# A change to a kernel

A Trainium2 kernel in raw Bass. Each change is traced through the code before it is run; then its result is given, and at the end why.

## The inputs

From the reference program:

~~~python
D_MODEL = 1024
BATCH = 1
SEQ = 2048
DEPTH = 1
HEAD_DIM = 64
ROPE_THETA = 10000.0
RMS_EPS = 1e-6
NEG_INF = -1e30
DIL_PAIRS = ((128, 1), (512, 4), (2048, 16))
DIL_HEADS = 4
DIL_TOTAL_HEADS = len(DIL_PAIRS) * DIL_HEADS
DIL_W = DIL_TOTAL_HEADS * HEAD_DIM
DIL_BLOCK = 64
SWA_Q_HEADS = 8
SWA_KV_HEADS = 2
SWA_WINDOW = 128
SWA_BLOCK = 128
SWA_QW = SWA_Q_HEADS * HEAD_DIM
SWA_KVW = SWA_KV_HEADS * HEAD_DIM
N_BRANCHES = 2
IN_SPLITS = tuple(int(v) for v in np.cumsum([DIL_W, DIL_W, DIL_W, SWA_QW, SWA_KVW, SWA_KVW, D_MODEL]))
IN_WIDTH = 3 * DIL_W + SWA_QW + 2 * SWA_KVW + N_BRANCHES * D_MODEL
MOE_GROUPS = 4
EXPERTS_PER_GROUP = 8
N_EXPERTS = MOE_GROUPS * EXPERTS_PER_GROUP
TOP_K = 2
D_EXPERT = 512
MOE_BLOCK = 128
N_MOD = 6
kernel_name = 'hybrid_dilated_swa_hmoe_adaln_encoder'
_drawn_inputs = setup_inputs
def setup_inputs(seed: int = 0) -> dict:
    key = jax.random.key(seed)
    ks = jax.random.split(key, 20)
    f32 = jnp.float32
    nrm = lambda k, shape, fan: jax.random.normal(k, shape, f32) * (fan ** -0.5)
    L, D = DEPTH, D_MODEL
    return {
        'x': jax.random.normal(ks[0], (BATCH, SEQ, D), f32),
        'c': jax.random.normal(ks[1], (BATCH, D), f32),
        'positions': jnp.broadcast_to(jnp.arange(SEQ, dtype=jnp.int32), (BATCH, SEQ)),
        'w_ada': nrm(ks[2], (L, D, N_MOD * D), D),
        'b_ada': 0.02 * jax.random.normal(ks[3], (L, N_MOD * D), f32),
        'g_mix': 1.0 + 0.05 * jax.random.normal(ks[4], (L, D), f32),
        'w_in': nrm(ks[5], (L, D, IN_WIDTH), D),
        'sink_logits': jax.random.normal(ks[6], (L, SWA_Q_HEADS), f32),
        'w_branch_a': nrm(ks[7], (L, DIL_HEADS * HEAD_DIM, D), DIL_HEADS * HEAD_DIM),
        'w_branch_b': nrm(ks[8], (L, SWA_QW, D), SWA_QW),
        'w_out': nrm(ks[9], (L, D, D), D),
        'g_ffn': 1.0 + 0.05 * jax.random.normal(ks[10], (L, D), f32),
        'w_group': nrm(ks[11], (L, D, MOE_GROUPS), D),
        'b_group': 0.01 * jax.random.normal(ks[12], (L, MOE_GROUPS), f32),
        'w_route': nrm(ks[13], (L, D, N_EXPERTS), D),
        'b_route': 0.01 * jax.random.normal(ks[14], (L, N_EXPERTS), f32),
        'w_expert_gate': nrm(ks[15], (L, N_EXPERTS, D, D_EXPERT), D),
        'w_expert_up': nrm(ks[16], (L, N_EXPERTS, D, D_EXPERT), D),
        'w_expert_down': nrm(ks[17], (L, N_EXPERTS, D_EXPERT, D), D_EXPERT),
        'g_final': 1.0 + 0.05 * jax.random.normal(ks[18], (D,), f32),
    }
def setup_inputs(seed=0):
    import zlib
    import numpy as np
    out = dict(_drawn_inputs(seed))
    spreads = {}
    factors = {'sink_logits': 8.0, 'b_group': 3.189, 'b_route': 3.824}
    for name, (base, spread) in spreads.items():
        noise = np.random.default_rng([zlib.crc32(name.encode()), seed]).standard_normal(out[name].shape)
        drawn = base * np.exp(spread * noise) if base else spread * noise
        out[name] = __import__('jax').numpy.asarray(drawn.astype(out[name].dtype))
    for name, factor in factors.items():
        out[name] = (out[name] * factor).astype(out[name].dtype)
    return out
~~~

## The kernel

This version passes the check below. Parts that the changes do not touch are left out, as marked.

~~~python
import numpy as np
import concourse.bass as bass
from concourse import mybir
from contextlib import ExitStack
F32 = mybir.dt.float32
F32R = mybir.dt.float32r
BF16 = mybir.dt.bfloat16
F16 = mybir.dt.float16
I32 = mybir.dt.int32
ALU = mybir.AluOpType
ACT = mybir.ActivationFunctionType
AX = mybir.AxisListType
ds = bass.ds
P = 128
SEQ = 2048
D = 1024
KD = D // P
TT = SEQ // P
HD = 64
HALF = HD // 2
# ... lines 21 to 23 left out
SCALE = HD ** -0.5
EPS = 1e-6
# ... lines 26 to 28 left out
E = 32
GROUPS = 4
PER_GROUP = E // GROUPS
DE = 512
KE = DE // P
BLK = 128
MAX_BLOCKS = SEQ * 2 // BLK + E
CHUNK = 512
PAD_ROWS = P
ROUND = 4
ROUNDS = SEQ // P // ROUND
FIRST_MOD = 4
LAG = ROUND + 1
# ... lines 42 to 50 stand in the diff
PASSES = 8
# ... lines 52 to 56 left out
STAT = HD + 2
OUT_K = 6
GATE_COLS = KD * 2 * P + OUT_K * P
CHUNKS = SEQ // CHUNK
TILES = CHUNK // P
NJOBS = 6
def wait(eng, sem, n):
    if not (isinstance(n, int) and n <= 0):
        eng.wait_ge(sem, n)
class Chain:
    def __init__(self, eng, sem):
        self.eng, self.sem, self.n = eng, sem, 0
# ... lines 69 to 72 left out
    def join(self):
        wait(self.eng, self.sem, self.n)
def two_pi_parts():
    rest, parts = 2 * np.pi, []
    for bits in (8, 10, 24):
        scale = 2.0 ** (bits - 1 - np.floor(np.log2(rest)))
# ... lines 79 to 84 left out
def body(nc, A, out, ctx):
# ... lines 86 to 94 left out
    class Plan:
        def __init__(self, at):
            self.at = at
        def __call__(self, name, shape, dt=F32):
            size = int(np.prod(shape[1:])) * {F32: 4, F32R: 4, I32: 4, BF16: 2, F16: 2}[dt]
            t = nc.alloc_sbuf_tensor_at("sb_" + name, shape, dt, offset=self.at)
            self.at += (size + 31) // 32 * 32
            return t
    base = nc.sbuf_base
    base = (base + 31) // 32 * 32
# ... lines 105 to 110 stand in the diff
    hT = keep("hT", [P, KD, SEQ])
    after_hT = keep.at
# ... lines 113 to 116 left out
    cos_t = top("cos_t", [P, 3 * TT, HALF])
    sin_t = top("sin_t", [P, 3 * TT, HALF])
# ... lines 119 to 125 left out
    ang, turn = sin_t, cos_t
    m2 = Plan(after_hT)
# ... lines 128 to 133 stand in the diff
    kT_dil = m2("kT_dil", [P, SEQ + 2 * HD])
    v_dil = m2("v_dil", [P, TT + 1, P])
    kT_swa_at = m2.at
# ... lines 137 to 150 left out
    late_sum = [m2(f"late_sum{c}", [P, CHUNK]) for c in range(2)]
    late_row = m2("late_row", [1, CHUNK])
    assert m2.at <= top_start, (m2.at, top_start)
    in_swa = Plan(kT_swa_at + P * 4)
    late_bias = in_swa("late_bias", [1, CHUNK])
# ... lines 156 to 172 stand in the diff
    x_hi = [m4(f"x_hi{c}", [P, KD, CHUNK], F32R) for c in range(2)]
# ... lines 174 to 206 left out
    x_in = [m5(f"x_in{c}", [P, D]) for c in range(2)]
# ... lines 208 to 277 left out
    acc = m9("acc", [P, 2 * ROUND, D])
# ... lines 279 to 288 left out
    bank = [ctx.enter_context(nc.psum_tensor(f"bank{i}", [P, 512], F32)) for i in range(3)]
    S_ps = ctx.enter_context(nc.psum_tensor("S_ps", [P, 2, 512], F32))
    E_ps = ctx.enter_context(nc.psum_tensor("E_ps", [P, 2, 512], F32))
    O_ps = ctx.enter_context(nc.psum_tensor("O_ps", [P, 512], F32))
    PS = [bank[0], bank[1], bank[2], S_ps[:, 0, :], S_ps[:, 1, :], E_ps[:, 0, :], E_ps[:, 1, :], O_ps]
    sems = {}
    def sem(name):
        if name not in sems:
            sems[name] = ctx.enter_context(nc.semaphore(name))
        return sems[name]
# ... lines 299 to 301 left out
    block = ctx.enter_context(nc.Block())
# ... lines 303 to 324 left out
    def ring_count(e, j):
        first = 2 if j % RING >= 2 * RING - KD else 1
# ... lines 327 to 332 stand in the diff
        if isinstance(T, int) and T - after >= KD - 1 and (T - after) % KD == KD - 1 and (T - after) // KD < LATE_CHUNKS:
            return (T - after) // KD
        return None
# ... lines 336 to 359 left out
        for T in range(STEPS, STEPS + 3):
# ... lines 361 to 363 left out
    JOBS = ([(0, "b", k) for k in range(4)], [(u, "a", k) for k in range(2) for u in range(2)], [(1, "b", k) for k in range(4)],
# ... lines 365 to 367 left out
    JOB_STEP = 2
# ... lines 369 to 374 left out
    def _(sp):
        xv = A["x"].rearrange("a (t p) n -> p (a t) n", p=P)
        wq = A["w_qkv"].rearrange("n (k p) m -> p n k m", p=P)
# ... lines 378 to 389 stand in the diff
            sp.dma_start(late_w[m % 2][:].rearrange("p (a n) -> p a n", a=1), wv[:, k:k + 1, j * CHUNK:(j + 1) * CHUNK]).then_inc(sem(f"late_in{m % 2}"), 16)
        def late_offsets_in(i):
            wait(sp, sem("late_rows"), i)
            j = FIRST_MOD + i
            sp.dma_start(late_bias[:], A["b_ada"][0:1, j * CHUNK:(j + 1) * CHUNK]).then_inc(sem("g_in"), 16)
            if j // 2 == 4:
                sp.dma_start(late_gain[:], A["g_ffn"][0:1, (j % 2) * CHUNK:(j % 2 + 1) * CHUNK]).then_inc(sem("g_in"), 16)
        def late_out(i):
            sp.wait_ge(sem("late_rows"), i + 1)
            j = FIRST_MOD + i
            sp.dma_start(rows_d[j // 2:j // 2 + 1, (j % 2) * CHUNK:(j % 2 + 1) * CHUNK], late_row[:]).then_inc(sem("rows_out"), 16)
# ... lines 401 to 404 left out
            sp.dma_start(w_raw[c][:].rearrange("p (a b m) -> p a b m", a=1, b=1), wq[:, ds(n // TT, 1), ds(t // 2, 1), c * PIECE:(c + 1) * PIECE]).then_inc(sem(f"w_in{c}"), 16)
# ... lines 406 to 429 stand in the diff
            if late_piece(T) is not None and T + 1 < LATE:
                late_in(T + 1)
            if late_piece(T) is not None and T % KD == KD // 2:
# ... lines 433 to 435 left out
            if g is not None:
                S = T - 3
                s, t = (S // TT) % 2, tile_of(S)
                tok = first_token(g, t)
                for u in units(g):
                    sp.wait_ge(sem("o_done"), unit(g, S, u) + 1)
                    if g < 3:
                        d = dilation(g)
                        dst = o_dil[g:g + 1, ds(tok, P, step=d), ds(s * (2 * STAT), 2 * STAT)]
                        src = o_row[1 - c][u][:].rearrange("p h m -> p (h m)")
                        dst = dst.rearrange("a p m -> (a p) m")
                    else:
                        dst = o_swa[ds(tok, P), ds(s * 256 + u * 128, 128)].rearrange("p (h m) -> p h m", h=2)
                        src = o_row[1 - c][u][:, :, 0:HD]
# ... lines 450 to 534 left out
                sp.wait_ge(sem("gu_lo_ready"), k - RING + 1)
# ... lines 536 to 539 left out
                    sp.wait_ge(sem("gu_lo_ready"), KD * (e + 1) + j - RING + 1)
                elif isinstance(e, int) and e == 0:
                    sp.wait_ge(sem("gu_lo_ready"), KD - RING + j + 1)
                elif j < RING - KE:
                    sp.wait_ge(sem("gu_lo_ready"), KD * e + RING + j + 1)
                else:
                    sp.wait_ge(sem("dn_lo_ready"), KE * e - RING + j + 1)
# ... lines 547 to 554 left out
            sp.wait_ge(sem("dn_lo_ready"), KE * (E - 2) + k + 1)
            dn_piece(E - 1, k, (KD + k) % RING)
        sp.wait_ge(sem("dn_lo_ready"), KE * E)
        for t, row in ((gt2b, rows_d[5:6, :]), (gfb, A["g_final"].rearrange("(a n) -> a n", a=1))):
# ... lines 559 to 593 left out
    @block.gpsimd
    def _(pool):
# ... lines 596 to 601 stand in the diff
        for k in range(HALF):
            last = nc.gpsimd.memset(invf[:, k:k + 1], float(inv_freq[k]))
# ... lines 604 to 630 left out
        def lower_first(i):
# ... lines 632 to 644 stand in the diff
        for t, lo, hi in ((kT_dil, 0, HD), (kT_dil, HD + SEQ, 2 * HD + SEQ), (kT_swa, 0, P), (kT_swa, P + SEQ, 2 * P + SEQ)):
            ch(nc.gpsimd.memset(t[:, lo:hi], 0.0))
        ch(nc.gpsimd.memset(v_dil[0:HD, 0, :], 0.0))
# ... lines 648 to 720 left out
    def _(act):
        act.wait_ge(sem("c_in"), 16)
        nc.scalar.activation(c_sil[:], c_col[:], ACT.Silu).then_inc(sem("c_silu"), 1)
        def raise_tile(T, c, g):
            tok = first_token(g, tile_of(T))
            nc.scalar.activation(h_hi[c][:], hT[:, :, ds(tok, P, step=dilation(g))], ACT.Copy).then_inc(sem("h_hi_ready"), 1)
        def raise_piece(T, c):
# ... lines 728 to 731 left out
            nc.scalar.activation(w_hi[:, ds(k, 1), c * PIECE:(c + 1) * PIECE], raw, ACT.Copy).then_inc(sem("w_hi_ready"), 1)
# ... lines 733 to 761 stand in the diff
            act.wait_ge(sem("proj_done"), T + 1)
            wait(act, sem("rot_done"), T)
            t = tile_of(T)
            src = bank[c]
# ... lines 766 to 773 left out
        def step(T, c, gs, loads):
# ... lines 775 to 779 left out
            def probs_T(u):
# ... lines 781 to 783 left out
                src = E_ps[:, 0, :] if g3 < 3 else E_ps[:, :, 0:384]
                if g3 < 3:
                    src = src.rearrange("p (h w) -> p h w", h=2)
                nc.scalar.activation(eT[:, :, 0:w], src, ACT.Copy).then_inc(sem("eT_ready"), 1)
            def exponentials(u):
# ... lines 789 to 791 left out
                row = o_row[c][u]
                for h in range(2):
                    last = nc.scalar.activation(e_sb[u][:, h, 0:w], e_sb[u][:, h, 0:w], ACT.Exp, bias=row[:, h, HD:HD + 1],
                                                scale=SCALE, accum_out=row[:, h, HD + 1:HD + 2])
# ... lines 796 to 852 left out
        for q in range(CHUNKS):
            more = q + 1 < CHUNKS
            for n in range(KD):
# ... lines 856 to 869 left out
                    raise_chunk(q + 1, n, (q + 1) % 2)
                act.wait_ge(sem("merged"), N + 1)
                act.dma_start(mT_d[:, n:n + 1, q * CHUNK:(q + 1) * CHUNK], mg[c][:].rearrange("p (a s) -> p a s", a=1)).then_inc(sem(f"mT_out{c}"), 16)
        def high_out(k):
            act.wait_ge(sem(f"slot_in{k % 4}"), 16 * (MOD_LOADS + k // 4 + 1))
            nc.scalar.activation(wo_hi[:, k, :], wo_raw[k % 4][:], ACT.Copy).then_inc(sem("wo_hi_ready"), 1)
        high_out(0)
        def high_tile(t, c, i):
            act.wait_ge(sem(f"m_in{c}"), 16 * (i + 1))
            wait(act, sem("y_done"), t - 1)
            nc.scalar.activation(m_hi[c][:], m_in[c][:], ACT.Copy).then_inc(sem("m_hi_ready"), 1)
        def norm_tile(t, c):
            act.wait_ge(sem("x1_ready"), t + 1)
            nc.scalar.activation(sq2[:], x1[c][:], ACT.Square, accum_out=st2[:, 0:1]).then_inc(sem("sumsq"), 1)
            act.wait_ge(sem("meansq"), ROUNDS + t + 1)
            nc.scalar.activation(st2[:, 2:3], st2[:, 1:2], ACT.Sqrt).then_inc(sem("rms"), 1)
        def evict_tile(t):
            act.wait_ge(sem("h2T_done"), t + 1)
            for j in range(2):
                last = nc.scalar.activation(h2T[:, 4 * j:4 * j + 4, :], PS[4 + j][:].rearrange("p (k s) -> p k s", k=4), ACT.Copy)
# ... lines 890 to 911 left out
            nc.scalar.activation(t[:], t[:], ACT.Exp).then_inc(sem("exponentials"), 1)
# ... lines 913 to 921 stand in the diff
            for k in range(KE):
                slot = (KD + k) % RING
                act.wait_ge(sem(f"ring_in{slot}"), ring_count(e, KD + k) - extra)
                nc.scalar.activation(dn_hi[:, k, :], w_in[slot][:], ACT.Copy).then_inc(sem("dn_hi_ready"), 1)
# ... lines 926 to 932 left out
        def rows_out(g):
            act.wait_ge(sem("down_done"), g + 1)
            act.wait_ge(sem("y_free"), g + 1)
# ... lines 936 to 946 stand in the diff
            nc.scalar.activation(h_hiT[:], PS[6][:].rearrange("p (k s) -> p k s", k=KE), ACT.Copy).then_inc(sem("hT_high"), 1)
# ... lines 948 to 950 left out
        act.sem_inc(sem("y_ready"), 1)
# ... lines 952 to 972 stand in the diff
            act.wait_ge(sem(f"slot_in{r}"), 16 * (MOD_LOADS + OUT_LOADS) + 32 * (q + 1))
            wait(act, sem(f"out_stored{r}"), 16 * q)
            act.sem_inc(sem("last_waits"), 1)
            w0 = pair_w[:, ds(t, 1), 0:1].rearrange("p a b -> p (a b)")
            nc.scalar.activation(acc_row(t), yp[r][:, 0, :], ACT.Copy, scale=w0).then_inc(sem("first_weighed"), 1)
        def roots(q):
            act.wait_ge(sem("meansq"), ROUNDS + TT + q + 1)
            nc.scalar.activation(rms3[:], ms3[:], ACT.Sqrt).then_inc(sem("rms"), 1)
        def last_round(q, more):
            for r in range(ROUND):
# ... lines 983 to 989 left out
                wait(act, sem("sumsq"), 2 * TT + t)
                act.wait_ge(sem("acc_ready"), t + 1)
                act.sem_inc(sem("last_waits"), 1)
                nc.scalar.activation(sq3[:], acc_row(t), ACT.Square, accum_out=ssq3[:, r:r + 1]).then_inc(sem("sumsq"), 1)
# ... lines 994 to 999 left out
    @block.vector
# ... lines 1001 to 1025 stand in the diff
        pf = pos_f[:].rearrange("p (t a) -> p t a", a=1).broadcast_to([P, 3 * TT, HALF])
# ... lines 1027 to 1048 stand in the diff
            row = tile_of(S) + (0 if g == 3 else TT * g)
            nh = 4 if g < 3 else 5
            dve.wait_ge(sem("proj_evicted"), S + 1)
            wait(dve, sem("qkT_done"), S)
# ... lines 1053 to 1062 left out
        def late_add(m):
            i, k = m // KD, m % KD
            dve.wait_ge(sem(f"late_in{m % 2}"), 16 * (m // 2 + 1))
            wait(dve, sem("late_added"), m)
            acc, w, by = late_sum[i % 2][:], late_w[m % 2][:], c_sil[:, k:k + 1]
            if k == 0:
                wait(dve, sem("late_mm"), i - 1)
                ins = nc.vector.tensor_scalar(acc, w, by, None, ALU.mult)
            else:
                ins = nc.vector.scalar_tensor_tensor(acc, w, by, acc, ALU.mult, ALU.add)
            ins.then_inc(sem("late_added"), 1)
        def late_take(i):
            j = FIRST_MOD + i
            dve.wait_ge(sem("late_mm"), i + 1)
            dve.wait_ge(sem("g_in"), 32 + 16 * (i + 1) + 16 * min(max(j - 7, 0), 2))
            wait(dve, sem("rows_out"), 16 * i)
            ins = nc.vector.tensor_tensor(late_row[:], PS[4][0:1, :], late_bias[:], ALU.add)
            if j // 2 == 4:
                link(ins)
                ins = nc.vector.scalar_tensor_tensor(late_row[:], late_row[:], 1.0, late_gain[:], ALU.add, ALU.mult)
            ins.then_inc(sem("late_rows"), 1)
        def step(T, c, gs, loads):
            g1, g2, g3 = gs[2], gs[3], gs[4]
            if g1 is not None:
                S = T - 1
# ... lines 1088 to 1098 left out
                else:
# ... lines 1100 to 1105 stand in the diff
                    n = unit(g2, S, u)
# ... lines 1107 to 1109 left out
                    if g2 < 3:
                        src = S_ps[:, 0, :].rearrange("p (h w) -> p h w", h=2)
                        mk = mask_dil
                    else:
                        src, mk = S_ps[:, :, 0:384], mask_swa
# ... lines 1115 to 1131 left out
                if g3 is not None and u in units(g3):
                    S = T - 3
                    n = unit(g3, S, u)
                    row = o_row[1 - c][u]
                    dve.wait_ge(sem("pv_done"), n + 1)
                    src = O_ps[:, 0:P].rearrange("p (h m) -> p h m", h=2)
                    if g3 < 3:
                        nc.vector.tensor_copy(row[:, :, 0:HD], src).then_inc(sem("o_done"), 1)
                    else:
# ... lines 1141 to 1143 left out
                        nc.vector.reciprocal(rden[:], rden[:]).then_inc(sem("den_step"), 1)
                        dve.wait_ge(sem("den_step"), 2 * (n - SWA_T0) + 2)
                        rb = rden[:].rearrange("p (h a) -> p h a", a=1).broadcast_to([P, 2, HD])
# ... lines 1147 to 1156 stand in the diff
            at = (slice(None), ds(k, 1), ds(q * CHUNK, CHUNK))
            nc.vector.tensor_tensor(hT_lo[at], hT[at], x_hi[cc][:, ds(k, 1), :].bitcast(F32), ALU.subtract).then_inc(sem("x_lo_ready"), 1)
        def merge_link(ins, n):
            ins.then_inc(sem("merge_step"), 1)
            dve.wait_ge(sem("merge_step"), n)
        def merge_tile(j):
            n = 8 * j
            rows = od[j % 2][:].rearrange("p g (h m) -> p g h m", m=STAT)
# ... lines 1165 to 1183 left out
        def lower_rows(q):
            for b in range(3):
                dve.wait_ge(sem("o_hi_ready"), 3 * q + b + 1)
                at = (slice(None), slice(2 * b, 2 * b + 2), slice(None))
# ... lines 1188 to 1223 left out
            dve.wait_ge(sem("sumsq"), 1 * TT + t + 1)
            nc.vector.tensor_scalar(st2[:, 1:2], st2[:, 0:1], 1.0 / D, EPS, ALU.mult, ALU.add).then_inc(sem("meansq"), 1)
            dve.wait_ge(sem("rms"), ROUNDS + t + 1)
            nc.vector.reciprocal(st2[:, 3:4], st2[:, 2:3]).then_inc(sem("rstd"), 1)
            dve.wait_ge(sem("rstd"), ROUNDS + t + 1)
# ... lines 1229 to 1318 left out
        dve.sem_inc(sem("tables_ready"), 1)
        def gate_up_low(e, k, slot, count):
# ... lines 1321 to 1328 stand in the diff
                dve.wait_ge(sem("dn_hi_ready"), KE * e + k + 1)
                nc.vector.tensor_tensor(dn_lo[:, k, :], w_in[(KD + k) % RING][:], dn_hi[:, k, :].bitcast(F32), ALU.subtract).then_inc(sem("dn_lo_ready"), 1)
        def rows_low(g):
            dve.wait_ge(sem("xT_high"), g + 1)
# ... lines 1333 to 1342 stand in the diff
            gate_up_low(0, k, (k + 2 * RING - KD) % RING, k + 1)
# ... lines 1344 to 1361 stand in the diff
            steps_done = [0]
            def link3(ins):
                steps_done[0] += 1
                ins.then_inc(sem("last_step"), 1)
                dve.wait_ge(sem("last_step"), 2 * t + steps_done[0])
            w1 = pair_w[:, ds(t, 1), 1:2].rearrange("p a b -> p (a b)")
            row = acc_row(t)
# ... lines 1369 to 1373 left out
            dve.wait_ge(sem("sumsq"), 2 * TT + ROUND * (q + 1))
            nc.vector.tensor_scalar(ms3[:], ssq3[:], 1.0 / D, EPS, ALU.mult, ALU.add).then_inc(sem("meansq"), 1)
        def inverse_roots(q):
            dve.wait_ge(sem("rms"), ROUNDS + TT + q + 1)
            nc.vector.reciprocal(rstd3[:], rms3[:]).then_inc(sem("rstd"), 1)
            dve.wait_ge(sem("rstd"), ROUNDS + TT + q + 1)
# ... lines 1380 to 1403 left out
    @block.tensor
# ... lines 1405 to 1434 stand in the diff
                for a, (x, w) in enumerate(((h_hi, w_hi), (h_hi, w_lo), (h_lo, w_hi))):
                    last = nc.tensor.matmul(bank[c][:, 0:PASS_COLS].rearrange("p (a m) -> p a m", a=1), x[c][:, k, :], w[:, ds(row + k, 1), :], start=(k == 0 and a == 0), stop=(k == KD - 1 and a == 2))
            if ks[-1] == KD - 1:
                last.then_inc(sem("proj_done"), 1)
        def step(T, c, gs, loads):
            g, g1, g2, g3 = gs[1], gs[2], gs[3], gs[4]
            if g is not None:
                pe.wait_ge(sem("h_lo_ready"), T + 1)
                pe.wait_ge(sem("w_lo_ready"), TT * (T // TT) + TT)
                wait(pe, sem("proj_evicted"), T - 1)
                project(T, c, g, (0, 1, 2, 3))
            if late_due(T, 2) is not None:
                i = late_due(T, 2)
                pe.wait_ge(sem("late_added"), KD * (i + 1))
                wait(pe, sem("late_rows"), i)
                nc.tensor.matmul(PS[4][0:1, :], ones_col[:], late_sum[i % 2][:], start=True, stop=True).then_inc(sem("late_mm"), 1)
            if g1 is not None:
                pe.wait_ge(sem("rot_done"), T)
                tb = bank[2]
                if g1 < 3:
                    nc.tensor.transpose(tb[:, 0:P], qk_rot[:, 0:P], ident[:])
# ... lines 1456 to 1464 left out
            for u in (0, 1):
# ... lines 1466 to 1473 left out
                if g2 is not None and u in units(g2):
                    S = T - 2
# ... lines 1476 to 1493 left out
                if g3 is not None and u in units(g3):
                    S = T - 3
# ... lines 1496 to 1619 left out
        def turn_rows(g):
            pe.wait_ge(sem("xg_in"), 16 * (g + 1))
            wait(pe, sem("xT_ready"), g)
            for k in range(KD):
                last = nc.tensor.transpose(PS[2 + k // 4][:, (k % 4) * P:(k % 4 + 1) * P], xg[:, k * P:(k + 1) * P], ident[:])
# ... lines 1625 to 1633 stand in the diff
                                                start=(k == 0 and a == 0), stop=(k == KD - 1 and a == 2))
# ... lines 1635 to 1643 stand in the diff
                                                start=(k == 0 and a == 0), stop=(k == KE - 1 and a == 2))
# ... lines 1645 to 1657 left out
        with pe.Fori(1, total - 1) as g:
            turn_rows(g + 1)
            e_was = expert(g - 1)
# ... lines 1661 to 1669 left out
def kernel(**inputs):
# ... lines 1671 to 1695 left out
    for n, v in laid.items():
        arrays[f"in_{n}"] = v = _np.ascontiguousarray(v)
        A[n] = nc.dram_tensor(f"in_{n}", v.shape, _mybir.dt.from_np(v.dtype), kind="ExternalInput").ap()
# ... lines 1699 to 1702 left out
~~~

## The check

Each version is built for the chip and then run in the instruction-level simulator with its race detector on. The run must end, and the outputs must be finite and agree with the reference within bounds. A version can fail by a data race, a semaphore race, a deadlock, NaN or inf, wrong values, a read of memory that it has not written, or a refusal by the build. The simulator fills memory that was never written with NaN and refuses most reads of bytes that still belong to an earlier tile.

## Change 1, to the kernel above

~~~diff
--- before.py
+++ after.py
@@ -42,9 +42,13 @@
 RING = 6
 PIECES = KD + KE
 assert PIECES == 2 * RING
+EARLY, LATER = range(KD // 2), range(KD // 2, KD)
 MOD_CHUNKS = N_MOD * D // CHUNK
 MOD_HALVES = 2 * FIRST_MOD
-MOD_LOADS = MOD_HALVES // 4
+WADA = 3
+MOD_LOADS = 0
+XBUF = 3
+POOL_ROWS = ((1, 3), (1, 3), (1, 3), (3,))
 LATE_CHUNKS = MOD_CHUNKS - FIRST_MOD
 LATE = LATE_CHUNKS * KD
 OUT_LOADS = KD // 4
@@ -105,6 +109,7 @@
     keep = Plan(base)
     ident = keep("ident", [P, P])
     ones_col = keep("ones_col", [P, 1])
+    eps_col = keep("eps_col", [P, 1])
     c_sil = keep("c_sil", [P, KD])
     A1 = keep("A1", [P, KD])
     B1 = keep("B1", [P, KD])
@@ -128,6 +133,7 @@
     w_raw = [m2(f"w_raw{c}", [P, PIECE]) for c in range(2)]
     w_hi = m2("w_hi", [P, 2 * KD, PASS_COLS], F32R)
     first_pass_end = m2.at + KD * PASS_COLS * 4
+    w_lo_at = m2.at
     w_lo = m2("w_lo", [P, 2 * KD, PASS_COLS], F32R)
     h_hi = [m2(f"h_hi{c}", [P, KD, P], F32R) for c in range(2)]
     h_lo = [m2(f"h_lo{c}", [P, KD, P], F32R) for c in range(2)]
@@ -156,17 +162,18 @@
     late_gain = in_swa("late_gain", [1, CHUNK])
     m0 = Plan(first_pass_end)
     w_first = m0("w_first", [P, KD, PASS_COLS])
+    wada = [m0(f"wada{r}", [P, KD // 2, CHUNK]) for r in range(WADA)]
     c_col = m0("c_col", [P, KD])
     bias_col = m0("bias_col", [P, 2 * KD])
     gain_col = m0("gain_col", [P, KD])
-    wada = [m0(f"wada{r}", [P, KD // 2, CHUNK]) for r in range(4)]
-    x_round = [m0(f"x_round{c}", [P, ROUND, D]) for c in range(2)]
-    xn = [m0(f"xn{c}", [P, D]) for c in range(2)]
-    sq1 = m0("sq1", [P, D])
-    ssq1 = m0("ssq1", [P, ROUND])
-    ms1 = m0("ms1", [P, ROUND])
-    rms1 = m0("rms1", [P, ROUND])
-    rstd1 = m0("rstd1", [P, ROUND])
+    x_round = [m0(f"x_round{c}", [P, ROUND, D]) for c in range(XBUF)]
+    ssq1 = m0("ssq1", [P, TT])
+    rms1 = m0("rms1", [P, TT])
+    rstd1 = m0("rstd1", [P, TT])
+    in_lo = Plan(w_lo_at)
+    sq1 = in_lo("sq1", [P, D])
+    mod_sum = [in_lo(f"mod_sum{c}", [P, CHUNK]) for c in range(2)]
+    assert in_lo.at <= first_pass_end
     assert m0.at <= top_start, (m0.at, top_start)
     m4 = Plan(after_hT)
     hT_lo = Plan(after_hT - KD * SEQ * 4)("hT_lo", [P, KD, SEQ], F32R)
@@ -327,6 +334,9 @@
         return 16 * (first + 2 * e + j // RING + 1)
     def group_of(T):
         return min(max(T, 0) // TILES_PER_GROUP, 3)
+    TURN_BANKS = 7
+    def turn_bank(n):
+        return PS[(0, 1, 3, 4, 5, 6, 7)[n % TURN_BANKS]][:]
     def late_piece(T):
         return T if isinstance(T, int) and 0 <= T < LATE else None
     def late_due(T, after):
@@ -378,12 +388,11 @@
         wv = A["w_ada"].rearrange("a (k p) n -> p (a k) n", p=P)
         def ada_half(n):
             j, h = n // 2, n % 2
-            wait(sp, sem("mod_mm"), n - 3)
-            sp.dma_start(wada[n % 4][:], wv[:, h * (KD // 2):(h + 1) * (KD // 2), j * CHUNK:(j + 1) * CHUNK]).then_inc(sem(f"slot_in{n % 4}"), 16)
+            wait(sp, sem("mod_added"), (KD // 2) * (n - WADA + 1))
+            sp.dma_start(wada[n % WADA][:], wv[:, h * (KD // 2):(h + 1) * (KD // 2), j * CHUNK:(j + 1) * CHUNK]).then_inc(sem(f"slot_in{n % WADA}"), 16)
         def x_in_round(q):
-            for r in range(2):
-                wait(sp, sem(f"xn_ready{r}"), ROUND // 2 * (q - 1))
-            sp.dma_start(x_round[q % 2][:], xv[:, ROUND * q:ROUND * (q + 1), :]).then_inc(sem(f"x_in{q % 2}"), 16)
+            wait(sp, sem("xT_done"), KD * (q - XBUF + 1))
+            sp.dma_start(x_round[q % XBUF][:], xv[:, ROUND * q:ROUND * (q + 1), :]).then_inc(sem(f"x_in{q % 2}"), 16)
         def late_in(m):
             wait(sp, sem("late_added"), m - 1)
             j, k = FIRST_MOD + m // KD, m % KD
@@ -406,24 +415,25 @@
         sp.dma_start(c_col[:], A["c"].rearrange("a (k p) -> p (a k)", p=P), allow_slow_non_contiguous=True).then_inc(sem("c_in"), 16)
         sp.dma_start(bias_col[:], A["b_ada"][0:1, 0:2 * D].rearrange("a (j p) -> p (a j)", p=P), allow_slow_non_contiguous=True).then_inc(sem("g_in"), 16)
         sp.dma_start(gain_col[:], A["g_mix"][0:1, :].rearrange("a (j p) -> p (a j)", p=P), allow_slow_non_contiguous=True).then_inc(sem("g_in"), 16)
-        x_in_round(0)
         pos = A["positions"]
         sp.dma_start(pos_i[:, 0:TT], pos.rearrange("a (t i) -> i (a t)", i=P), allow_slow_non_contiguous=True).then_inc(sem("pos_in"), 16)
         for r in range(4):
             sp.dma_start(pos_i[:, TT + 4 * r:TT + 4 * r + 4], pos.rearrange("a (b i r) -> r i (a b)", i=P, r=4)[r], allow_slow_non_contiguous=True).then_inc(sem("pos_in"), 16)
         sp.dma_start(pos_i[:, 2 * TT:3 * TT], pos.rearrange("a (i r) -> i (a r)", i=P)).then_inc(sem("pos_in"), 16)
         sp.dma_start(sink_bc[:], A["sink_logits"][0:1, :].broadcast_to([P, SWA_HEADS])).then_inc(sem("pos_in"), 16)
+        x_in_round(0)
+        x_in_round(1)
         for n in range(MOD_HALVES):
             ada_half(n)
-        x_in_round(1)
+        x_in_round(2)
+        x_in_round(3)
         for h in range(2):
             rows = slice(h * (KD // 2), (h + 1) * (KD // 2))
             sp.dma_start(w_first[:, rows, :].rearrange("p (a k) m -> p a k m", a=1), wq[:, 0:1, rows, :]).then_inc(sem(f"w_in{h}"), 16)
         for n in range(TT, TT + 2):
             piece(n, n % 2)
-        x_in_round(2)
-        x_in_round(3)
         sp.wait_ge(sem("h_all"), TT)
+        sp.wait_ge(sem("h_all_act"), TT)
         late_in(0)
         def step(T, c, gs, loads):
             g = gs[4]
@@ -596,6 +606,7 @@
         ch = Chain(pool, sem("pool_chain"))
         ch(nc.gpsimd.memset(ident[:], 0.0))
         ch(nc.gpsimd.memset(ones_col[:], 1.0))
+        ch(nc.gpsimd.memset(eps_col[:], EPS))
         ch.join()
         nc.gpsimd.affine_select(out=ident[:], in_=ident[:], compare_op=ALU.not_equal, fill=1.0, base=0,
                                 pattern=[[-1, P]], channel_multiplier=1).then_inc(sem("ident_ready"), 1)
@@ -632,13 +643,29 @@
             pool.wait_ge(sem("w_hi_ready"), 4 * (i + 1))
             rows = slice(2 * i, 2 * i + 2)
             nc.gpsimd.tensor_tensor(w_lo[:, rows, :], w_first[:, rows, :], w_hi[:, rows, :].bitcast(F32), ALU.subtract).then_inc(sem("w_lo_ready"), 4)
-        for t in range(1, TT, 2):
-            pool.wait_ge(sem("rstd"), t // ROUND + 1)
-            wait(pool, sem("xT_done"), t - 1)
-            nc.gpsimd.tensor_scalar(xn[1][:], x_round[t // ROUND % 2][:, t % ROUND, :], rstd1[:, t % ROUND:t % ROUND + 1], None, ALU.mult).then_inc(sem("xn_ready1"), 1)
-            if t >= TT // 2:
-                lower_first((t - TT // 2) // 2)
+        def scale_rows(q):
+            pool.wait_ge(sem("rstd"), q + 1)
+            for r in POOL_ROWS[q]:
+                row = x_round[q % XBUF][:, r, :]
+                nc.gpsimd.tensor_scalar(row, row, rstd1[:, ROUND * q + r:ROUND * q + r + 1], None, ALU.mult).then_inc(sem("xn_pool"), 1)
+        scale_rows(0)
+        pool.wait_ge(sem("turned"), 1)
+        lim = 3.1415925
+        nc.gpsimd.tensor_scalar(ang[:], ang[:], lim, -lim, ALU.min, ALU.max).then_inc(sem("reduced"), 1)
+        pool.wait_ge(sem("reduced"), 1)
+        ch(nc.gpsimd.tensor_scalar(turn[:], ang[:], -1.0, None, ALU.mult))
+        ch.join()
+        ch(nc.gpsimd.tensor_tensor(turn[:], turn[:], ang[:], ALU.min))
+        ch.join()
+        nc.gpsimd.tensor_scalar(turn[:], turn[:], float(np.pi / 2), None, ALU.add).then_inc(sem("reduced"), 1)
+        for q in range(1, ROUNDS):
+            scale_rows(q)
+        pool.wait_ge(sem("sumsq"), TT)
+        pool.wait_ge(sem("mod_mm"), FIRST_MOD)
+        for i in range(KD // 2):
+            lower_first(i)
         pool.wait_ge(sem("h_all"), TT)
+        pool.wait_ge(sem("h_all_act"), TT)
         lower_tile(0, 0, 0)
         for q in qst:
             ch(nc.gpsimd.memset(q[:], 0.0))
@@ -733,29 +760,47 @@
         def squares(q):
             act.wait_ge(sem(f"x_in{q % 2}"), 16 * (q // 2 + 1))
             for r in range(ROUND):
-                wait(act, sem("sumsq"), ROUND * q + r)
-                nc.scalar.activation(sq1[:], x_round[q % 2][:, r, :], ACT.Square, accum_out=ssq1[:, r:r + 1]).then_inc(sem("sumsq"), 1)
-            act.wait_ge(sem("meansq"), q + 1)
-            nc.scalar.activation(rms1[:], ms1[:], ACT.Sqrt).then_inc(sem("rms"), 1)
-        def scale_row(t):
-            act.wait_ge(sem("rstd"), t // ROUND + 1)
-            wait(act, sem("xT_done"), t - 1)
-            nc.scalar.activation(xn[0][:], x_round[t // ROUND % 2][:, t % ROUND, :], ACT.Copy, scale=rstd1[:, t % ROUND:t % ROUND + 1]).then_inc(sem("xn_ready0"), 1)
+                t = ROUND * q + r
+                wait(act, sem("sumsq"), t)
+                nc.scalar.activation(sq1[:], x_round[q % XBUF][:, r, :], ACT.Square, accum_out=ssq1[:, t:t + 1]).then_inc(sem("sumsq"), 1)
+            act.wait_ge(sem("sumsq"), ROUND * (q + 1))
+            at = slice(ROUND * q, ROUND * (q + 1))
+            nc.scalar.activation(rms1[:, at], ssq1[:, at], ACT.Sqrt, bias=eps_col[:, 0:1], scale=1.0 / D).then_inc(sem("rms"), 1)
+        def scale_rows(q):
+            act.wait_ge(sem("rstd"), q + 1)
+            for r in range(ROUND):
+                if r not in POOL_ROWS[q]:
+                    row = x_round[q % XBUF][:, r, :]
+                    nc.scalar.activation(row, row, ACT.Copy, scale=rstd1[:, ROUND * q + r:ROUND * q + r + 1]).then_inc(sem("xn_act"), 1)
+        def take_blocks(q):
+            act.wait_ge(sem("columns"), 1)
+            for k in range(1, KD, 2):
+                act.wait_ge(sem("xT_done"), KD * q + k + 1)
+                nc.scalar.activation(hT[:, k, q * CHUNK:(q + 1) * CHUNK], turn_bank(KD * q + k), ACT.Identity, bias=B1[:, k:k + 1], scale=A1[:, k:k + 1]).then_inc(sem("h_all_act"), 1)
         def raise_first(i):
             act.wait_ge(sem(f"w_in{i // 2}"), 16)
             rows = slice(2 * i, 2 * i + 2)
             nc.scalar.activation(w_hi[:, rows, :], w_first[:, rows, :], ACT.Copy).then_inc(sem("w_hi_ready"), 4)
-        for q in range(ROUNDS):
-            squares(q)
-            if q == 1:
-                act.wait_ge(sem("reduced"), 2)
-                nc.scalar.activation(sin_t[:], ang[:], ACT.Sin).then_inc(sem("angles_ready"), 1)
-                nc.scalar.activation(cos_t[:], turn[:], ACT.Sin).then_inc(sem("angles_ready"), 1)
-            for r in range(0, ROUND, 2):
-                scale_row(ROUND * q + r)
-                if q >= 2:
-                    raise_first(2 * (q - 2) + r // 2)
+        act.wait_ge(sem("ident_ready"), 1)
+        squares(0)
+        scale_rows(0)
+        squares(1)
+        scale_rows(1)
+        act.wait_ge(sem("reduced"), 2)
+        nc.scalar.activation(sin_t[:], ang[:], ACT.Sin).then_inc(sem("angles_ready"), 1)
+        nc.scalar.activation(cos_t[:], turn[:], ACT.Sin).then_inc(sem("angles_ready"), 1)
+        take_blocks(0)
+        squares(2)
+        scale_rows(2)
+        take_blocks(1)
+        squares(3)
+        scale_rows(3)
+        take_blocks(2)
+        for i in range(KD // 2):
+            raise_first(i)
+        take_blocks(3)
         act.wait_ge(sem("h_all"), TT)
+        act.wait_ge(sem("h_all_act"), TT)
         raise_tile(0, 0, 0)
         act.wait_ge(sem("attn_consts"), 1)
         def take_projection(T, c, g):
@@ -913,9 +958,9 @@
         def gate_up_high(e, k, slot, count):
             act.wait_ge(sem(f"ring_in{slot}"), count)
             nc.scalar.activation(gu[:, ds(gu_row(e, 0, k), 1), :], w_in[slot][:].rearrange("p (a n) -> p a n", a=1), ACT.Copy).then_inc(sem("gu_hi_ready"), 1)
-        def next_expert_high(g, e):
+        def next_expert_high(g, e, pieces):
             wait(act, sem("gu_done"), g)
-            for j in range(KD):
+            for j in pieces:
                 gate_up_high(e + 1, j, j % RING, ring_count(e, j))
         def down_high(g, e, extra=0):
             wait(act, sem("down_done"), g)
@@ -936,11 +981,12 @@
             for j in range(2):
                 last = nc.scalar.activation(y_sb[:, j * 512:(j + 1) * 512], PS[4 + j][:], ACT.Copy)
             last.then_inc(sem("y_ready"), 1)
-        def block(g):
+        def block_head(g):
             act.wait_ge(sem("gu_done"), g + 1)
             wait(act, sem("hT_done"), g)
             nc.scalar.activation(hg[:], PS[0][:], ACT.Silu).then_inc(sem("silu_done"), 1)
             rows_T(g + 1)
+        def block_tail(g):
             if not isinstance(g, int):
                 rows_out(g - 1)
             act.wait_ge(sem("hT_done"), g + 1)
@@ -952,21 +998,27 @@
         act.wait_ge(sem("tables_ready"), 1)
         total = act.value_load(ends[0:1, E - 1:E], min_val=E, max_val=MAX_BLOCKS)
         rows_T(0)
-        next_expert_high(0, 0)
-        block(0)
+        block_head(0)
+        next_expert_high(0, 0, range(KD))
+        block_tail(0)
         down_high(0, 0)
         with act.Fori(1, total) as g:
             e = act.value_load(expert_of[0:1, ds(g, 1)], min_val=0, max_val=E - 1)
             e_was = act.value_load(expert_of[0:1, ds(g - 1, 1)], min_val=0, max_val=E - 1)
             with act.If(e_was < e):
                 with act.If(e < E - 1):
-                    next_expert_high(g, e)
-            block(g)
-            with act.If(e_was < e):
-                with act.If(e < E - 1):
+                    next_expert_high(g, e, EARLY)
+                    block_head(g)
+                    next_expert_high(g, e, LATER)
+                    block_tail(g)
                     down_high(g, e)
                 with act.Else():
+                    block_head(g)
+                    block_tail(g)
                     down_high(g, e, 16)
+            with act.Else():
+                block_head(g)
+                block_tail(g)
         rows_out(total - 1)
         def weigh(q, r):
             t = ROUND * q + r
@@ -1001,25 +1053,34 @@
     def _(dve):
         ch = Chain(dve, sem("dve_chain"))
         link = lambda ins: (ch(ins), ch.join())
+        def add_chunk(j):
+            for k in range(KD):
+                n, m = 2 * j + k // (KD // 2), KD * j + k
+                if k % (KD // 2) == 0:
+                    dve.wait_ge(sem(f"slot_in{n % WADA}"), 16 * (n // WADA + 1))
+                wait(dve, sem("mod_added"), m)
+                acc, w, by = mod_sum[j % 2][:], wada[n % WADA][:, k % (KD // 2), :], c_sil[:, k:k + 1]
+                if k == 0:
+                    wait(dve, sem("mod_mm"), j - 1)
+                    ins = nc.vector.tensor_scalar(acc, w, by, None, ALU.mult)
+                else:
+                    ins = nc.vector.scalar_tensor_tensor(acc, w, by, acc, ALU.mult, ALU.add)
+                ins.then_inc(sem("mod_added"), 1)
         def take_columns():
-            dve.wait_ge(sem("mod_mm"), MOD_HALVES)
+            dve.wait_ge(sem("mod_mm"), FIRST_MOD)
             dve.wait_ge(sem("g_in"), 32)
             link(nc.vector.tensor_tensor(B1[:], bank[2][:, 0:KD], bias_col[:, 0:KD], ALU.add))
             link(nc.vector.tensor_tensor(A1[:], bank[2][:, KD:2 * KD], bias_col[:, KD:2 * KD], ALU.add))
             link(nc.vector.scalar_tensor_tensor(A1[:], A1[:], 1.0, gain_col[:], ALU.add, ALU.mult))
+            dve.sem_inc(sem("columns"), 1)
         def row_stats(q):
-            dve.wait_ge(sem("sumsq"), ROUND * (q + 1))
-            nc.vector.tensor_scalar(ms1[:], ssq1[:], 1.0 / D, EPS, ALU.mult, ALU.add).then_inc(sem("meansq"), 1)
             dve.wait_ge(sem("rms"), q + 1)
-            for r in range(2):
-                wait(dve, sem(f"xn_ready{r}"), ROUND // 2 * q)
-            nc.vector.reciprocal(rstd1[:], rms1[:]).then_inc(sem("rstd"), 1)
-        def take_tile(t):
-            dve.wait_ge(sem("xT_done"), t + 1)
-            for k in range(KD):
-                src = PS[3 + 2 * (t % 2) + k // 4][:, (k % 4) * P:(k % 4 + 1) * P]
-                last = nc.vector.tensor_scalar(hT[:, k, t * P:(t + 1) * P], src, A1[:, k:k + 1], B1[:, k:k + 1], ALU.mult, ALU.add)
-            last.then_inc(sem("h_all"), 1)
+            at = slice(ROUND * q, ROUND * (q + 1))
+            nc.vector.reciprocal(rstd1[:, at], rms1[:, at]).then_inc(sem("rstd"), 1)
+        def take_blocks(q):
+            for k in range(0, KD, 2):
+                dve.wait_ge(sem("xT_done"), KD * q + k + 1)
+                nc.vector.tensor_scalar(hT[:, k, q * CHUNK:(q + 1) * CHUNK], turn_bank(KD * q + k), A1[:, k:k + 1], B1[:, k:k + 1], ALU.mult, ALU.add).then_inc(sem("h_all"), 1)
         dve.wait_ge(sem("pos_in"), 112)
         dve.wait_ge(sem("invf_ready"), 1)
         link(nc.vector.tensor_copy(pos_f[:], pos_i[:]))
@@ -1027,22 +1088,24 @@
         fr = invf[:].rearrange("p (a f) -> p a f", a=1).broadcast_to([P, 3 * TT, HALF])
         link(nc.vector.tensor_tensor(ang[:], pf, fr, ALU.mult))
         link(nc.vector.tensor_scalar(turn[:], ang[:], float(1 / (2 * np.pi)), MAGIC, ALU.mult, ALU.add))
-        row_stats(0)
         link(nc.vector.tensor_scalar(turn[:], turn[:], -MAGIC, None, ALU.add))
         for part in PI2:
             link(nc.vector.scalar_tensor_tensor(ang[:], turn[:], -part, ang[:], ALU.mult, ALU.add))
-        lim = 3.1415925
-        nc.vector.tensor_scalar(ang[:], ang[:], lim, -lim, ALU.min, ALU.max).then_inc(sem("reduced"), 1)
-        dve.wait_ge(sem("reduced"), 1)
-        link(nc.vector.scalar_tensor_tensor(turn[:], ang[:], -1.0, ang[:], ALU.mult, ALU.max))
-        nc.vector.tensor_scalar(turn[:], turn[:], -1.0, float(np.pi / 2), ALU.mult, ALU.add).then_inc(sem("reduced"), 1)
+        dve.sem_inc(sem("turned"), 1)
         link(nc.vector.tensor_scalar(nsink[:], sink_bc[:], -1.0, None, ALU.mult))
+        row_stats(0)
+        dve.wait_ge(sem("c_silu"), 1)
+        add_chunk(0)
         row_stats(1)
+        for j in range(1, FIRST_MOD):
+            add_chunk(j)
         take_columns()
-        for t in range(TT):
-            take_tile(t)
-            if t % ROUND == ROUND - 1 and t // ROUND + 2 < ROUNDS:
-                row_stats(t // ROUND + 2)
+        take_blocks(0)
+        take_blocks(1)
+        row_stats(2)
+        take_blocks(2)
+        row_stats(3)
+        take_blocks(3)
         dve.wait_ge(sem("attn_consts"), 1)
         dve.wait_ge(sem("angles_ready"), 2)
         def rotary(S, g):
@@ -1100,6 +1163,10 @@
                     nc.vector.tensor_copy(kT_swa[0:HD, ds(P + t * P, P)], tb[0:HD, 2 * P:3 * P])
                     last = nc.vector.tensor_copy(kT_swa[HD:P, ds(P + t * P, P)], tb[0:HD, 2 * P:3 * P])
                 last.then_inc(sem("qk_ready"), 1)
+            if late_piece(T) is not None:
+                late_add(T)
+            if late_due(T, 3) is not None:
+                late_take(late_due(T, 3))
             for u in (0, 1):
                 if g2 is not None and u in units(g2):
                     S = T - 2
@@ -1147,10 +1214,6 @@
                         nc.vector.tensor_tensor(row[:, :, 0:HD], src, rb, ALU.mult).then_inc(sem("o_done"), 1)
             if gs[1] == 3 and g2 != 3:
                 rotary(T, 3)
-            if late_piece(T) is not None:
-                late_add(T)
-            if late_due(T, 3) is not None:
-                late_take(late_due(T, 3))
         schedule(dve, step)
         def lower_chunk(q, k, cc):
             dve.wait_ge(sem("x_hi_ready"), KD * q + k + 1)
@@ -1321,8 +1384,8 @@
             dve.wait_ge(sem("gu_hi_ready"), count)
             raw = w_in[slot][:].rearrange("p (a n) -> p a n", a=1)
             nc.vector.tensor_tensor(gu[:, ds(gu_row(e, 1, k), 1), :], raw, gu[:, ds(gu_row(e, 0, k), 1), :].bitcast(F32), ALU.subtract).then_inc(sem("gu_lo_ready"), 1)
-        def next_expert_low(e):
-            for j in range(KD):
+        def next_expert_low(e, pieces):
+            for j in pieces:
                 gate_up_low(e + 1, j, j % RING, KD * (e + 1) + j + 1)
         def down_low(e):
             for k in range(KE):
@@ -1333,10 +1396,11 @@
             for j in range(2):
                 last = nc.vector.tensor_tensor(x_loT[:, 4 * j:4 * j + 4, :], PS[2 + j][:].rearrange("p (k s) -> p k s", k=4), x_hiT[:, 4 * j:4 * j + 4, :].bitcast(F32), ALU.subtract)
             last.then_inc(sem("xT_ready"), 1)
-        def block(g):
+        def block_head(g):
             dve.wait_ge(sem("silu_done"), g + 1)
             nc.vector.tensor_tensor(hg[:], hg[:], PS[1][:], ALU.mult).then_inc(sem("h_ready"), 1)
             rows_low(g + 1)
+        def block_tail(g):
             dve.wait_ge(sem("hT_high"), g + 1)
             nc.vector.tensor_tensor(h_loT[:], PS[6][:].rearrange("p (k s) -> p k s", k=KE), h_hiT[:].bitcast(F32), ALU.subtract).then_inc(sem("hT_ready"), 1)
         for k in range(KD):
@@ -1344,18 +1408,25 @@
         dve.wait_ge(sem("tables_ready"), 1)
         total = dve.value_load(ends[0:1, E - 1:E], min_val=E, max_val=MAX_BLOCKS)
         rows_low(0)
-        next_expert_low(0)
-        block(0)
+        block_head(0)
+        next_expert_low(0, range(KD))
+        block_tail(0)
         down_low(0)
         with dve.Fori(1, total) as g:
             e = dve.value_load(expert_of[0:1, ds(g, 1)], min_val=0, max_val=E - 1)
             e_was = dve.value_load(expert_of[0:1, ds(g - 1, 1)], min_val=0, max_val=E - 1)
             with dve.If(e_was < e):
                 with dve.If(e < E - 1):
-                    next_expert_low(e)
-            block(g)
-            with dve.If(e_was < e):
+                    next_expert_low(e, EARLY)
+                    block_head(g)
+                    next_expert_low(e, LATER)
+                with dve.Else():
+                    block_head(g)
+                block_tail(g)
                 down_low(e)
+            with dve.Else():
+                block_head(g)
+                block_tail(g)
         dve.wait_ge(sem("rows_in"), 112)
         def total_row(q, r):
             t = ROUND * q + r
@@ -1405,30 +1476,30 @@
     def _(pe):
         pe.wait_ge(sem("ident_ready"), 1)
         pe.wait_ge(sem("c_silu"), 1)
-        def mod_chunk(j):
-            for h in range(2):
-                n = 2 * j + h
-                pe.wait_ge(sem(f"slot_in{n % 4}"), 16 * (n // 4 + 1))
+        def mod_columns(j):
+            pe.wait_ge(sem("mod_added"), KD * (j + 1))
             for c in range(CHUNK // P):
-                col = bank[2][:, 4 * j + c:4 * j + c + 1]
-                for k in range(KD):
-                    w = wada[(2 * j + k // (KD // 2)) % 4][:, k % (KD // 2), c * P:(c + 1) * P]
-                    last = nc.tensor.matmul(col, w, c_sil[:, k:k + 1], start=(k == 0), stop=(k == KD - 1))
-            last.then_inc(sem("mod_mm"), 2)
-        def turn_first(t):
-            pe.wait_ge(sem(f"xn_ready{t % 2}"), t // 2 + 1)
-            wait(pe, sem("h_all"), t - 1)
-            for k in range(KD):
-                last = nc.tensor.transpose(PS[3 + 2 * (t % 2) + k // 4][:, (k % 4) * P:(k % 4 + 1) * P], xn[t % 2][:, k * P:(k + 1) * P], ident[:])
-            last.then_inc(sem("xT_done"), 1)
-        for j in range(FIRST_MOD):
-            mod_chunk(j)
-            if j == 1:
-                turn_first(0)
-                turn_first(1)
-        for t in range(2, TT):
-            turn_first(t)
+                last = nc.tensor.matmul(bank[2][:, 4 * j + c:4 * j + c + 1], mod_sum[j % 2][:, c * P:(c + 1) * P], ones_col[:], start=True, stop=True)
+            last.then_inc(sem("mod_mm"), 1)
+        def turn_blocks(q, ks):
+            pe.wait_ge(sem("xn_pool"), sum(len(rows) for rows in POOL_ROWS[:q + 1]))
+            pe.wait_ge(sem("xn_act"), sum(ROUND - len(rows) for rows in POOL_ROWS[:q + 1]))
+            for k in ks:
+                n = KD * q + k
+                if n >= TURN_BANKS:
+                    pe.wait_ge(sem("h_all_act" if (n - TURN_BANKS) % 2 else "h_all"), (n - TURN_BANKS) // 2 + 1)
+                for r in range(ROUND):
+                    last = nc.tensor.transpose(turn_bank(n)[:, r * P:(r + 1) * P], x_round[q % XBUF][:, r, k * P:(k + 1) * P], ident[:])
+                last.then_inc(sem("xT_done"), 1)
+        mod_columns(0)
+        turn_blocks(0, range(TURN_BANKS))
+        for j in range(1, FIRST_MOD):
+            mod_columns(j)
+        turn_blocks(0, range(TURN_BANKS, KD))
+        for q in range(1, ROUNDS):
+            turn_blocks(q, range(KD))
         pe.wait_ge(sem("h_all"), TT)
+        pe.wait_ge(sem("h_all_act"), TT)
         def project(T, c, g, ks):
             row = ((T // TT) % 2) * KD
             for k in ks:
@@ -1625,9 +1696,9 @@
             last.then_inc(sem("xgT_done"), 1)
         def gate_up(g, e):
             pe.wait_ge(sem("xT_ready"), g + 1)
-            pe.wait_ge(sem("gu_lo_ready"), KD * (e + 1))
             wait(pe, sem("h_ready"), g)
             for k in range(KD):
+                pe.wait_ge(sem("gu_lo_ready"), KD * e + k + 1)
                 for j in range(2):
                     for a, (x, part) in enumerate(((x_hiT, 0), (x_hiT, 1), (x_loT, 0))):
                         last = nc.tensor.matmul(PS[j][:].rearrange("p (a n) -> p a n", a=1), x[:, k, :], gu[:, ds(gu_row(e, part, k), 1), j * DE:(j + 1) * DE],
@@ -1635,9 +1706,9 @@
             last.then_inc(sem("gu_done"), 1)
         def down(g, e):
             pe.wait_ge(sem("hT_ready"), g + 1)
-            pe.wait_ge(sem("dn_lo_ready"), KE * (e + 1))
             pe.wait_ge(sem("y_ready"), g + 1)
             for k in range(KE):
+                pe.wait_ge(sem("dn_lo_ready"), KE * e + k + 1)
                 for j in range(2):
                     for a, (x, w) in enumerate(((h_hiT, dn_hi), (h_hiT, dn_lo), (h_loT, dn_hi))):
                         last = nc.tensor.matmul(PS[4 + j][:], x[:, k, :], w[:, k, j * 512:(j + 1) * 512],
~~~

### Trace

1. Hunks in order.
   - Constants: `WADA = 3`, `MOD_LOADS = 0`, `XBUF = 3`, `POOL_ROWS`, `EARLY`/`LATER`.
   - New `eps_col`. `sq1` and `mod_sum` are laid at `w_lo_at`. m0 has 3 `wada`, 3 `x_round`, and no `xn` or `ms1`.
   - `turn_bank` rotates over seven PSUM banks.
   - SP: `ada_half` waits `mod_added`, and `x_in_round` waits `xT_done`.
   - Pool: row scaling in place and part of the angle reduction.
   - ACT: `squares` takes Sqrt straight from `ssq1`, and `take_blocks` signals `h_all_act`.
   - DVE: `add_chunk` forms the modulation sums, and `row_stats` is only a reciprocal.
   - `late_add`/`late_take` move earlier.
   - The expert loops are split into head and tail.
   - PE: `mod_columns`, `turn_blocks`, and per-k waits in `gate_up` and `down`.

2. Space. In m0, `wada` falls by 8192 bytes and `xn` plus `sq1` by 12288, while `x_round` grows by 16384, a net of about -4096. `sq1` (4096) and two `mod_sum` (4096) make 8192 bytes in the lower half of `w_lo`, guarded by an assert. Pool writes that half in `lower_first` only after `sumsq >= TT` and `mod_mm >= FIRST_MOD`, so the last readers are done. Closed.

3. Is `wada` overwritten while DVE reads it? Half n waits `(KD // 2) * (n - 2)`: n=3 waits 4, n=5 waits 12, n=7 waits 20. Half n-3 is used up at exactly 4(n-2), so the wait is exact. `mod_sum`: chunk 2 waits `mod_mm` 1 and chunk 3 waits 2. PE waits 8(j+1). Closed.

4. `x_in{q % 2}` now serves three buffers. Can round 2's increments meet the wait for round 0? Round 2 has no wait of its own (`KD * 0`), but SP first passes `ada_half(7)`, which needs `mod_added >= 20`. DVE passes 8 only after `row_stats(1)`, which needs `rms` 2, hence `squares(1)` and both x waits. Round 3 waits `xT_done >= 8`, when buffer 0 has been fully transposed. This suspicion fails.

5. Turn banks. n=7 reuses bank 0 and waits `h_all >= 1`; n=8 waits `h_all_act >= 1`; n=31 releases block 24, even, by `h_all >= 13`. DVE takes even k and ACT odd k, and each reaches 16 = TT. Each transpose group fills 4 x 128 columns of one bank. `bank[2]` is kept for `mod_columns`. Before n=7, PE has issued all four `mod_columns`, so `take_columns` can run. No cycle here.

6. In-place scaling. Pool and ACT take disjoint rows (2+2, then 1+3 in round 3), both after `rstd >= q+1`, which implies all squares of the round. `eps_col` is written before the join that precedes `ident_ready`, and ACT waits for `ident_ready` before `squares(0)`. The angle work on Pool starts after `turned`, and ACT waits `reduced >= 2`. The formula pi/2 + min(-a, a) equals pi/2 - |a|. Correct.

7. The `slot_in` counts. The mod halves now signal `slot_in{n % WADA}`: slot 0 gets n=0,3,6 for 48, slot 1 gets n=1,4,7 for 48, slot 2 gets n=2,5 for 32, and slot 3 gets 0. Before, all four got 32, matching `MOD_LOADS = 2`. `MOD_LOADS` is now 0, yet the semaphore name is the same. Who reads it later? `high_out` does:
   `act.wait_ge(sem(f"slot_in{k % 4}"), 16 * (MOD_LOADS + k // 4 + 1))`.
   For k=0 this is `slot_in0 >= 16`, while it already stands at 48. For k=1 it is 16 against 48, for k=2 16 against 32, for k=4 32 against 48. Only slot 3 still has an exact count.

8. Does something else order the load of `wo_raw[0]` before ACT's `activation(wo_hi[:, k, :], wo_raw[k % 4][:], ...)`? The load is a DMA whose completion is this semaphore. The Trainium skill (DMA: Bandwidth & Descriptors) says that the ordering a kernel author has is the completion semaphore at its full increment; neither queue nor issue order replaces it. The printed ACT lines before `high_out(0)` wait on `merged`, which says nothing of `wo_raw`. The SP issue lines are left out, but the old target of 48 shows that the wait was meant for the load after the mod loads. The read is unordered with the DMA write: a data race on SBUF. The stale wait is already met on every schedule by mod loads that DVE has waited for, so this is not two increments contending for one threshold.

9. The `meansq` counts. The removed `row_stats` line incremented `meansq` four times. Nothing new increments it in the first phase. `norm_tile(0)` still has `act.wait_ge(sem("meansq"), ROUNDS + t + 1)`, target 5. DVE raises `meansq` to 1 for t=0, then waits `rms >= ROUNDS + t + 1` = 5, while `rms` stands at 4 until ACT passes. ACT and DVE wait on each other: a hang, in the output phase, after `high_out(0)` on ACT's stream. `sumsq`, `rms` and `rstd` keep their old totals (16, 4, 4).

10. `late_take` moved ahead of the attention units. It reads PS[4], the second bank of `S_ps`. Group<3 scores use only `S_ps[:, 0, :]`, and `late_mm` is issued before PE's units of the prior step, so the earlier wait can be met. Whether late work ends before group 3 rests on `late_due` and constants partly left out; LATE is 64 steps.

11. Expert split. The PE wait `KD * e + k + 1` matches the order of the increments in `gate_up_low`, and the down count matches too. `block_head(0)` needs only expert 0's pieces, raised before the loop. In the loop, EARLY and LATER keep piece order on both engines, and both handle e = 31 without new gate pieces. No fault seen.

12. Ranking. Two faults stand: the stale `slot_in` waits and the short `meansq` count. ACT meets `high_out(0)` before any `norm_tile`, so the unordered read of `wo_raw` should be reported first; if the detector let it by, the run would stop at `meansq`. The forecast is a failure by data race, with a hang as the alternative.

Verdict before the run: it fails with a data race (chance of passing: 3 in 100).

### Result

The version was refused by the build.

~~~text
AssertionError: tensor_tensor on nc.gpsimd: min with in0 dt.float32, in1 dt.float32 and out dt.float32 has no Pool-engine datapath: with a floating-point out the Pool engine runs only pow, or add, subtract and mult on floating-point inputs (neuron-cc: NCC_IBIR766 "the Pool engine only supports pow/add/subtract/mult for float TensorTensor", or NCC_IXCG966 / NCC_IXCG083 when in0 is a 32- or 64-bit integer); use nc.vector.tensor_tensor
  line 1771, in kernel: build(nc, A, out)
  line 88, in build: body(nc, A, out, ctx)
  line 604, in body: @block.gpsimd
  line 658, in _: ch(nc.gpsimd.tensor_tensor(turn[:], turn[:], ang[:], ALU.min))
~~~

## Trying a fix

The message stops at line 658, `nc.gpsimd.tensor_tensor(turn[:], turn[:], ang[:], ALU.min)`: Pool runs a float tensor_tensor only as pow, add, subtract or mult. The change moved the angle fold from DVE to Pool and wrote -|a| as min(-a, a). A repair can take -|a| from operations Pool has: 2*min(a, 0) by `tensor_scalar`, then subtract a, gives -a above zero and a below it, exactly. Moving the fold back to DVE would undo the change. Two faults behind it, found in steps 7 to 9, are mended too: `slot_in` already holds 48, 48 and 32 from mod loads while `MOD_LOADS` is 0, so those loads get their own semaphores; `meansq` lost four increments, so both printed waits drop `ROUNDS`.

~~~diff
--- before.py
+++ after.py
@@ -390,5 +390,5 @@
             j, h = n // 2, n % 2
             wait(sp, sem("mod_added"), (KD // 2) * (n - WADA + 1))
-            sp.dma_start(wada[n % WADA][:], wv[:, h * (KD // 2):(h + 1) * (KD // 2), j * CHUNK:(j + 1) * CHUNK]).then_inc(sem(f"slot_in{n % WADA}"), 16)
+            sp.dma_start(wada[n % WADA][:], wv[:, h * (KD // 2):(h + 1) * (KD // 2), j * CHUNK:(j + 1) * CHUNK]).then_inc(sem(f"ada_in{n % WADA}"), 16)
         def x_in_round(q):
             wait(sp, sem("xT_done"), KD * (q - XBUF + 1))
@@ -654,7 +654,7 @@
         nc.gpsimd.tensor_scalar(ang[:], ang[:], lim, -lim, ALU.min, ALU.max).then_inc(sem("reduced"), 1)
         pool.wait_ge(sem("reduced"), 1)
-        ch(nc.gpsimd.tensor_scalar(turn[:], ang[:], -1.0, None, ALU.mult))
+        ch(nc.gpsimd.tensor_scalar(turn[:], ang[:], 0.0, 2.0, ALU.min, ALU.mult))
         ch.join()
-        ch(nc.gpsimd.tensor_tensor(turn[:], turn[:], ang[:], ALU.min))
+        ch(nc.gpsimd.tensor_tensor(turn[:], turn[:], ang[:], ALU.subtract))
         ch.join()
         nc.gpsimd.tensor_scalar(turn[:], turn[:], float(np.pi / 2), None, ALU.add).then_inc(sem("reduced"), 1)
@@ -927,5 +927,5 @@
             act.wait_ge(sem("x1_ready"), t + 1)
             nc.scalar.activation(sq2[:], x1[c][:], ACT.Square, accum_out=st2[:, 0:1]).then_inc(sem("sumsq"), 1)
-            act.wait_ge(sem("meansq"), ROUNDS + t + 1)
+            act.wait_ge(sem("meansq"), t + 1)
             nc.scalar.activation(st2[:, 2:3], st2[:, 1:2], ACT.Sqrt).then_inc(sem("rms"), 1)
         def evict_tile(t):
@@ -1029,5 +1029,5 @@
             nc.scalar.activation(acc_row(t), yp[r][:, 0, :], ACT.Copy, scale=w0).then_inc(sem("first_weighed"), 1)
         def roots(q):
-            act.wait_ge(sem("meansq"), ROUNDS + TT + q + 1)
+            act.wait_ge(sem("meansq"), TT + q + 1)
             nc.scalar.activation(rms3[:], ms3[:], ACT.Sqrt).then_inc(sem("rms"), 1)
         def last_round(q, more):
@@ -1058,5 +1058,5 @@
                 n, m = 2 * j + k // (KD // 2), KD * j + k
                 if k % (KD // 2) == 0:
-                    dve.wait_ge(sem(f"slot_in{n % WADA}"), 16 * (n // WADA + 1))
+                    dve.wait_ge(sem(f"ada_in{n % WADA}"), 16 * (n // WADA + 1))
                 wait(dve, sem("mod_added"), m)
                 acc, w, by = mod_sum[j % 2][:], wada[n % WADA][:, k % (KD // 2), :], c_sil[:, k:k + 1]
~~~

Pool now meets only subtract in `tensor_tensor`, with the same two joins, and `turn` again ends as pi/2 - |a|. `slot_in` starts at zero, which `MOD_LOADS = 0` assumes, and `meansq` reaches 1 for tile 0 and 17 for the first last round. New risks are three more semaphores, a left-out wait on `meansq` or `slot_in`, and a further fault in the moved late work or the split expert loops that the refused build never reached. A pass is likely. Chance of passing: 77 in 100.

The patched version failed with a semaphore race.

~~~text
SemaphoreRace: Activation (I-2468) waits for semaphore $110 w_in0 >= 16, which can be met by SP (I-288) (incremented it to 16) and also by SP (I-290) (incremented it to 32): on hardware the wait may pass after either.
~~~

### A second try, on top of the first

The first fault is gone: the build ends and the run starts; a race that the refusal hid now shows. SP's I-288 is likely the `w_first` load for h=0, and I-290 `piece(TT, 0)`, the next increment of `w_in0`. ACT's `raise_first(0)` waits for 16 of it, and nothing printed puts the piece after that wait or after the first load's landing, so engine increments of both could make up 16. Before the change, rounds 2 and 3 of x were issued behind both loads, and ACT took round 2 before `raise_first`, which likely settled both counts; the change moved those rounds ahead. A repair must order the pieces after `raise_first`'s waits on `w_in0` and `w_in1`: SP waits until `w_hi_ready` is TT, since four raises add 4 each.

~~~diff
--- before.py
+++ after.py
@@ -431,4 +431,5 @@
             rows = slice(h * (KD // 2), (h + 1) * (KD // 2))
             sp.dma_start(w_first[:, rows, :].rearrange("p (a k) m -> p a k m", a=1), wq[:, 0:1, rows, :]).then_inc(sem(f"w_in{h}"), 16)
+        sp.wait_ge(sem("w_hi_ready"), TT)
         for n in range(TT, TT + 2):
             piece(n, n % 2)
~~~

ACT raises `w_hi_ready` to 16 only after its waits on `w_in0` and `w_in1`, so both pieces add their increments afterwards. No cycle appears: by then SP has issued every modulation half, x round and first weight load, which is all that `raise_first` needs, and the pieces serve only later passes. Counts and space stay as they were. The risk left is a further fault in the late sums or the expert loops, which may lie beyond the point reached. Chance of passing: 77 in 100.

The patched version passed the check.

The passing run confirms that the angle fold is accepted and that the `w_in0` race is gone; the patched version was not run on a chip. The patch cures it: both pieces follow `raise_first`'s waits. It gives up issuing the two pieces while ACT still scales and transposed blocks are taken. What earlier order protected `w_in0` rests partly on left-out lines. The `slot_in` and `meansq` edits were not tested alone. The wait orders more than the race needs, and the second try's "must" is too strict: SP could instead wait for `w_in0` and `w_in1` to reach 16 before the pieces, whose increments would then follow the counted ones. The first try's "would undo the change" is too wide: moving the fold back to DVE would take back the angle fold alone.

## Why change 1 failed

The deciding rule comes from the message and concerns the two-tensor form on Pool; the `tensor_scalar` with `ALU.min, ALU.max` stays. Before the change DVE formed |a|, and no Pool datapath was asked for it.

The second fault has its own rule: where the increments are those of DMAs, as here, one that a wait for at least a count did not count, and that the waiting engine does not already know to have landed, must be ordered after the wait, or after the increments that it counted. The Trainium skill (DMA: Bandwidth & Descriptors) says that each engine a DMA uses finishes independently and adds its own share, so two DMAs in flight can fill one count together.

On a chip. The build refuses this version, so no program exists and nothing reaches a chip.

The trace in hindsight. Step 6 missed the refusal. It wrote "The formula pi/2 + min(-a, a) equals pi/2 - |a|. Correct.", which holds as algebra but not as a verdict on the code: it never asked whether Pool accepts each operation. The printed diff showed the warning: work left DVE for Pool as a float32 `tensor_tensor` with `ALU.min`, while the one in `lower_first` uses subtract. Step 12 then ranked only run-time faults, although a build refusal comes before any of them. Its "Two faults stand" also left out the `w_in0` race, whose wait in `raise_first(0)` ACT meets before `high_out(0)`.

Step 4 asked the right question of `x_in` alone. The change also moves `x_in_round(2)` and `x_in_round(3)` ahead of the `w_first` loads and the pieces, and no step put the question to `w_in0`.

The arithmetic of steps 7 and 9 holds on recount. Old `MOD_LOADS` was 2, so `high_out(0)` waited for 48, and the changed wait of 16 is already met by three mod loads. `norm_tile(0)` waited for `meansq` 5, with the first four increments gone. Both were mended before any run reached them, so that race and that hang are likely but were not run. The patched version has neither: the mod loads signal `ada_in`, and `norm_tile` waits for `t + 1`.

To carry over. When elementwise work moves to Pool, check each `tensor_tensor` operation against its dtypes before the algebra or the waits: by the message, with a floating-point out Pool runs there only pow, or add, subtract and mult on floating-point inputs. Build-time legality ranks above every run-time fault. When loads change places on a queue, recheck every semaphore that two loads share, also where those two kept their own order, as the `w_first` load and the piece did.
